# A change to a kernel

A Trainium2 kernel in Tile. Each change is traced through the code before it is run; then its result is given, and at the end why.

## The inputs

From the reference program:

~~~python
D_MODEL = 1024
BATCH = 1
SEQ = 1024
DEPTH = 2
CHUNK = 64
Q_BLOCK = 128
NORM_EPS = 1e-6
MLA_HEADS = 4
MLA_Q_RANK = 256
MLA_KV_RANK = 128
MLA_NOPE = 128
MLA_ROPE = 64
MLA_V = 128
MLA_WIDTH = MLA_HEADS * MLA_V
ROPE_THETA = 10000.0
SSD_HEADS = 8
SSD_HEAD_DIM = 64
SSD_WIDTH = SSD_HEADS * SSD_HEAD_DIM
SSD_GROUPS = 2
SSD_STATE = 128
SSD_CONV = 4
SSD_XBC = SSD_WIDTH + 2 * SSD_GROUPS * SSD_STATE
RWKV_HEADS = 8
RWKV_HEAD_DIM = 64
RWKV_WIDTH = RWKV_HEADS * RWKV_HEAD_DIM
DECAY_LORA = 64
ICLR_LORA = 64
DECAY_SCALE = 0.606531
GN_EPS = 64e-5
D_MIX = MLA_WIDTH + SSD_WIDTH + RWKV_WIDTH
IN_SPLIT_SIZES = (MLA_Q_RANK, MLA_KV_RANK, MLA_ROPE, MLA_WIDTH,
                  SSD_WIDTH, SSD_XBC, SSD_HEADS,
                  RWKV_WIDTH, RWKV_WIDTH, RWKV_WIDTH, DECAY_LORA, ICLR_LORA, RWKV_WIDTH)
D_IN = (MLA_Q_RANK + MLA_KV_RANK + MLA_ROPE + MLA_WIDTH + SSD_WIDTH + SSD_XBC + SSD_HEADS
        + 3 * RWKV_WIDTH + DECAY_LORA + ICLR_LORA + RWKV_WIDTH)
~~~

The reference program's inputs, by name, type and shape:

~~~text
x: float32 [1, 1024, 1024]
c: float32 [1, 1024]
positions: int32 [1, 1024]
ada_w: float32 [2, 1024, 3072]
ada_b: float32 [2, 3072]
norm_w: float32 [2, 1024]
w_in: float32 [2, 1024, 4680]
q_norm_w: float32 [2, 256]
w_uq: float32 [2, 256, 768]
kv_norm_w: float32 [2, 128]
w_ukv: float32 [2, 128, 1024]
conv_w: float32 [2, 4, 1024]
conv_b: float32 [2, 1024]
dt_bias: float32 [2, 8]
a_log: float32 [2, 8]
d_skip: float32 [2, 8]
ssd_norm_w: float32 [2, 512]
mu_rkv: float32 [2, 3, 512]
mu_w: float32 [2, 64]
mu_a: float32 [2, 64]
w0: float32 [2, 512]
w_lora_b: float32 [2, 64, 512]
a0: float32 [2, 512]
a_lora_b: float32 [2, 64, 512]
k_k: float32 [2, 512]
k_a: float32 [2, 512]
r_k: float32 [2, 8, 64]
lnx_w: float32 [2, 512]
lnx_b: float32 [2, 512]
w_out: float32 [2, 1536, 1024]
final_norm_w: float32 [1024]
~~~

## The kernel

This version passes the check below. Parts that the changes do not touch are left out, as marked.

~~~python
from contextlib import ExitStack
import concourse.bass as bass
import concourse.tile as tile
from concourse import bass_utils, mybir
from concourse._compat import with_exitstack
F32 = mybir.dt.float32
F32R = mybir.dt.float32r
I32 = mybir.dt.int32
AF = mybir.ActivationFunctionType
ALU = mybir.AluOpType
AX = mybir.AxisListType
L = 2
P = 128
KT = 8
HT = 512
NEG = -3.0e38
EPS = 1e-6
GN_EPS = 64e-5
DECAY = 0.606531
T_WA = 0
T_R, T_K, T_V, T_G = 1, 5, 9, 13
T_XBC = 17
T_KD = 25
T_Z = 26
T_Q = 30
T_KV = 32
T_GM = 33
N_TILES = 37
PP_NORM, PP_MUR, PP_MUK, PP_MUV, PP_MUWA = 0, 8, 12, 16, 20
PP_W0, PP_A0, PP_KK, PP_KA, PP_RK = 21, 25, 29, 33, 37
PP_LNW, PP_LNB, PP_SNW = 41, 45, 49
PP_CB, PP_CW = 53, 61
PP_QN, PP_KVN, PP_ADAB = 93, 95, 96
PP_DTB, PP_ALOG, PP_DSK, PP_FN = 120, 128, 136, 144
NPP = 152
C_ID, C_MD, C_SM, C_BO, C_ON, C_IF, C_SG, C_W0, C_S4 = 0, 128, 256, 768, 896, 1024, 1025, 1026, 1282
NCST = 1286
N_H2, N_RT, N_RI, N_RQ, N_RL, N_CT, N_WR, N_WL, N_WH, N_B2 = 18, 6, 2, 2, 3, 4, 3, 3, 3, 21
N_BK, N_GG, N_BX, N_AR, N_BM, N_TT, N_RV = 1, 4, 2, 1, 3, 2, 2
RW_T = 0
PS_BX = "ra"
FT = "mf"
FV = 6
NQ = 1
HG = 9
PS_TI = "ch"
PSB = dict(ra=1, ch=1, mf=2, tf=1, sc=2, pv=1)
PR_A, PR_B, PR_E, PR_H, PR_W, PR_F, PR_C, PR_D = 1000000, 1000000, 3000000, 3000000, 3000000, 0, 0, 3000000
ORDER = (T_WA, T_R, T_K, T_V, T_KD, T_XBC, T_XBC + 1, T_XBC + 4, T_XBC + 6, T_G, T_R + 1, T_K + 1, T_V + 1,
         T_XBC + 2, T_XBC + 3, T_XBC + 5, T_XBC + 7, T_Z, T_Z + 1, T_Z + 2, T_Z + 3, T_Q, T_Q + 1, T_KV, T_G + 1,
         T_R + 2, T_K + 2, T_V + 2, T_GM, T_GM + 1, T_G + 2, T_R + 3, T_K + 3, T_V + 3, T_GM + 2, T_GM + 3, T_G + 3)
HALO = set(range(T_WA, T_G)) | set(range(T_XBC, T_XBC + 8))
@with_exitstack
def hybrid_layers_kernel(ctx: ExitStack, tc: tile.TileContext, A, out, taps=None):
    nc = tc.nc
    taps = taps or {}
    V, S, G, PE, SP = nc.vector, nc.scalar, nc.gpsimd, nc.tensor, nc.sync
    mark = taps.get("_mark", lambda x: None)
    if "_wrap" in taps:
        V, S, G, PE, SP = (taps["_wrap"](x) for x in (V, S, G, PE, SP))
    TQ, AL, AS, BL, BM, BS, EQ = SP, S, S, S, SP, S, SP
    cpool = ctx.enter_context(tc.tile_pool(name="cpool", bufs=1))
    lpool = ctx.enter_context(tc.tile_pool(name="lpool", bufs=1))
    sm = ctx.enter_context(tc.tile_pool(name="sm", bufs=3))
    wp = ctx.enter_context(tc.tile_pool(name="wp", bufs=N_WH))
    hp = ctx.enter_context(tc.tile_pool(name="hp", bufs=N_H2))
    rup = ctx.enter_context(tc.tile_pool(name="rup", bufs=2))
    rkp = ctx.enter_context(tc.tile_pool(name="rkp", bufs=2))
    rtp = ctx.enter_context(tc.tile_pool(name="rtp", bufs=N_RT))
    rip = ctx.enter_context(tc.tile_pool(name="rip", bufs=N_RI))
    ctp = ctx.enter_context(tc.tile_pool(name="ctp", bufs=N_CT))
    rlp = ctx.enter_context(tc.tile_pool(name="rlp", bufs=N_RL))
    rqp = ctx.enter_context(tc.tile_pool(name="rqp", bufs=N_RQ))
    bp = ctx.enter_context(tc.tile_pool(name="bp", bufs=N_B2))
    dr = ctx.enter_context(tc.tile_pool(name="dr", bufs=2, space=bass.MemoryType.DRAM))
    ps = ctx.enter_context(tc.tile_pool(name="ps", bufs=2, space=bass.MemoryType.PSUM))
    ctr = [0]
    def nm(s):
        ctr[0] += 1
        return f"{s}{ctr[0]}"
    def mk(pool, tag, dshape, bufs=None):
        def f(shape=dshape, dt=F32):
            if bufs:
                return pool.tile(list(shape), dt, name=nm(tag), tag=tag, bufs=bufs)
            return pool.tile(list(shape), dt, name=nm(tag), tag=tag)
        return f
    h2 = mk(hp, "h2", (P, HT))
    bk = mk(lpool, "bk", (P, 1024), N_BK)
    gg = mk(rup, "gg", (P, 1024), N_GG)
    bx = mk(rup, "bx", (P, 1024), N_BX)
    ru = bx
    rk_ = mk(lpool, "wa", (P, HT), 1)
    ar = mk(rkp, "ar", (P, HT), N_AR)
    bm = mk(rkp, "bm", (P, HT), N_BM)
    tt = mk(rkp, "tt", (P, HT), N_TT)
    rv = mk(rkp, "rv", (P, HT), N_RV)
    rt = mk(rtp, "rt", (P, HT))
    ct = mk(ctp, "ct", (P, HT))
    ri = mk(rip, "ri", (P, HT + 3))
    rl = mk(rlp, "rl", (P, HT))
    rq = mk(rqp, "rq", (P, 256))
    b2 = mk(bp, "b2", (P, HT))
    def s1(n, tag=None, bufs=None):
        if bufs:
            return sm.tile([P, n], F32, name=nm("s"), tag=tag or f"s{n}", bufs=bufs)
        return sm.tile([P, n], F32, name=nm("s"), tag=tag or f"s{n}")
    def bank(tag):
        return ps.tile([P, HT], F32, name=nm("ps"), tag=tag, bufs=PSB[tag])
    def mm(o, lhsT, rhs, start=True, stop=True):
        PE.matmul(o, lhsT, rhs, start=start, stop=stop)
    def f32(ap):
        return ap.bitcast(F32)
    def bc(ap, axis, n):
        u = ap.unsqueeze(axis)
        shp = list(u.shape)
        shp[axis] = n
        return u.broadcast_to(shp)
    def hs_(e):
        return slice(64 * e, 64 * e + 64)
    cst = cpool.tile([P, NCST], F32, name="cst")
    SP.dma_start(cst, A["cst"])
    ident = cst[:, C_ID:C_ID + 128]
    mD = cst[:, C_MD:C_MD + 128]
# ... lines 124 to 129 left out
    nhalf = cpool.tile([P, 8], F32, name="nhalf")
    V.memset(nhalf, -0.5)
    cact = cpool.tile([P, KT], F32, name="cact")
    craw = s1(8)
    SP.dma_start(craw, A["c"])
    cth = s1(8)
    S.activation(cth, craw, AF.Tanh, scale=0.5)
    V.scalar_tensor_tensor(cth, cth, 1.0, craw, op0=ALU.add, op1=ALU.mult)
    V.tensor_scalar(cact, cth, 0.5, None, op0=ALU.mult)
    rope_d = dr.tile([2, 2, P, HT], F32, name="rope_d", bufs=1)
    def make_rope(hf):
        mark("rope0")
        pos_i = b2((P, HT), I32)
        SP.dma_start(pos_i, A["positions"][HT * hf:HT * hf + HT].partition_broadcast(P))
        pos = b2()
        V.tensor_copy(pos, pos_i)
        V.tensor_scalar(pos, pos, cst[:, C_IF:C_IF + 1], None, op0=ALU.mult)
        kk = b2()
        V.tensor_scalar(kk, pos, 0.15915494309189535, 12582912.0, op0=ALU.mult, op1=ALU.add)
# ... lines 149 to 153 left out
        V.tensor_scalar(cc, pos, 1.5707963267948966, None, op0=ALU.add)
        V.tensor_scalar(kk, cc, 3.141592653589793, None, op0=ALU.is_gt)
# ... lines 156 to 159 left out
        V.tensor_scalar(pos, pos, cst[:, C_SG:C_SG + 1], None, op0=ALU.mult)
        SP.dma_start(rope_d[0, hf], cc)
        SP.dma_start(rope_d[1, hf], pos)
    def split_w(src, n=HT):
        raw = wp.tile([P, HT], F32, name=nm("wr"), tag="wr", bufs=N_WR)
        hi = wp.tile([P, HT], F32R, name=nm("wh"), tag="wh")
        lo = wp.tile([P, HT], F32R, name=nm("wl"), tag="wl", bufs=N_WL)
        srcs = src if isinstance(src, list) else [(raw[:, 0:n], src)]
        with tc.high_priority(offset=PR_D):
            for dst, ap in srcs:
                SP.dma_start(dst if not callable(dst) else dst(raw), ap)
        with tc.high_priority(offset=PR_W):
            S.activation(hi[:, 0:n], raw[:, 0:n], AF.Copy)
            G.tensor_tensor(lo[:, 0:n], raw[:, 0:n], f32(hi[:, 0:n]), op=ALU.subtract)
        return hi, lo
    def colsum(acc, o, tag):
        pst = bank(tag)
        nj = o.shape[1]
        for j in range(nj):
            PE.transpose(pst[:, 128 * j:128 * j + 128], acc[:, 128 * j:128 * j + 128], ident)
        V.tensor_reduce(o, pst[:, 0:128 * nj].rearrange("p (j t) -> p j t", j=nj), axis=AX.X, op=ALU.add)
    def rms_fin(acc, mean_scale, eps, tag="tf", rtag=None, nj=4):
        r = s1(4, rtag or "rms" + tag, 2)[:, 0:nj]
        colsum(acc, r, tag)
        V.tensor_scalar(r, r, mean_scale, eps, op0=ALU.mult, op1=ALU.add)
        G.tensor_tensor(r, r, nhalf[:, 0:nj], op=ALU.pow)
        return r
    def rows_bcast(r, tag):
        pb = bank(tag)
        for j in range(r.shape[1]):
            PE.transpose(pb[:, 128 * j:128 * j + 128], r[:, j:j + 1].broadcast_to([P, P]), ident)
        return pb
    def layer_params(l):
        mark("params")
        pp = lpool.tile([P, NPP], F32, name=nm("pp"), tag="pp", bufs=2)
        SP.dma_start(pp, A["pp"][l])
        dp = lpool.tile([P, 96], F32, name=nm("dp"), tag="dp", bufs=2)
        d = {"_n": 0}
        def put(key, n, fn):
            o = d["_n"]
            ap = dp[:, o:o + n]
            fn(ap)
            d["_n"] = o + n
            d[key] = ap
        put("om", 13, lambda o: V.tensor_scalar(o, pp[:, PP_MUR:PP_MUR + 13], -1.0, 1.0, op0=ALU.mult, op1=ALU.add))
        put("w0a0h", 8, lambda o: V.tensor_scalar(o, pp[:, PP_W0:PP_W0 + 8], 0.5, None, op0=ALU.mult))
        put("kkh", 4, lambda o: V.tensor_scalar(o, pp[:, PP_KK:PP_KK + 4], 0.5, None, op0=ALU.mult))
        put("nkk", 4, lambda o: V.tensor_scalar(o, pp[:, PP_KK:PP_KK + 4], -1.0, None, op0=ALU.mult))
        put("kah", 4, lambda o: V.tensor_scalar(o, pp[:, PP_KA:PP_KA + 4], 0.5, None, op0=ALU.mult))
        put("omka", 4, lambda o: V.tensor_scalar(o, pp[:, PP_KA:PP_KA + 4], -0.5, 1.0, op0=ALU.mult, op1=ALU.add))
        put("cvh", 40, lambda o: V.tensor_scalar(o, pp[:, PP_CB:PP_CB + 40], 0.5, None, op0=ALU.mult))
        def aexp(o):
            S.activation(o, pp[:, PP_ALOG:PP_ALOG + 8], AF.Exp)
            V.tensor_scalar(o, o, -1.0, None, op0=ALU.mult)
        put("a", 8, aexp)
        d["pp"] = pp
        lora = lpool.tile([P, HT], F32, name=nm("lora"), tag="lora")
        SP.dma_start(lora, A["lora"][l])
        d["lora"] = lora
        d["halo"] = lpool.tile([P, 3 * T_Z], F32, name=nm("halo"), tag="halo")
        G.memset(d["halo"], 0.0)
        d["md"] = lpool.tile([P, 24], F32, name=nm("md"), tag="md", bufs=2)
        d["B"], d["A"], d["gate"] = d["md"][:, 0:8], d["md"][:, 8:16], d["md"][:, 16:24]
        d["St"] = lpool.tile([P, 4, 64], F32, name=nm("Srk"), tag="Srk")
        d["Sg"] = [lpool.tile([P, 256], F32, name=nm("Sg"), tag=f"Sg{g}") for g in range(2)]
        d["kn"] = [[dr.tile([P, HT], F32, name=nm("kn"), tag=f"kn{b}{h}") for h in range(4)] for b in range(2)]
        d["vv"] = [dr.tile([4, P, HT], F32, name=nm("vv"), tag=f"vv{b}") for b in range(2)]
        d["kpc"] = dr.tile([64, HT], F32, name=nm("kpc"), tag="kpc")
        return d
    def ada(l, d, m, g, alloc, acca, ahead=1):
        raws = []
        def fetch():
            if len(raws) < KT:
                t = alloc()[:, 0:HT]
                SP.dma_start(t, A["ada"][l, m, len(raws), :, HT * g:HT * g + HT])
                raws.append(t)
        for _ in range(ahead):
            fetch()
        for kt in range(KT):
            mark("ada")
            fetch()
            if kt == 0:
                acc = acca()[:, 0:HT]
            with tc.high_priority(offset=PR_E):
                if kt == 0:
                    V.tensor_scalar(acc, raws[kt], cact[:, 0:1], None, op0=ALU.mult)
                else:
                    V.scalar_tensor_tensor(acc, raws[kt], cact[:, kt:kt + 1], acc, op0=ALU.mult, op1=ALU.add)
            yield
        yield
        mark("ada")
        o = d["md"][:, 8 * m + 4 * g:8 * m + 4 * g + 4]
        colsum(acc, o, "mf")
        V.tensor_tensor(o, o, d["pp"][:, PP_ADAB + 8 * m + 4 * g:PP_ADAB + 8 * m + 4 * g + 4], op=ALU.add)
        if m == 1:
            V.scalar_tensor_tensor(o, o, 1.0, d["pp"][:, PP_NORM + 4 * g:PP_NORM + 4 * g + 4], op0=ALU.add, op1=ALU.mult)
    def aca():
        return lpool.tile([P, HT], F32, name=nm("ac"), tag="ac")
    def stat_ahead(x_d, sl, st):
        def load_x(kt):
            t = ct()
            SP.dma_start(t, x_d[:, kt, sl])
            return t
        mark("h")
        nxt = load_x(0)
        for kt in range(KT):
            mark("h")
            t, nxt = nxt, (load_x(kt + 1) if kt + 1 < KT else None)
            if kt == 0:
                acc = aca()
            with tc.high_priority(offset=PR_E):
                S.activation(acc if kt == 0 else t, t, AF.Square)
                if kt > 0:
                    V.tensor_tensor(acc, acc, t, op=ALU.add)
            yield
        yield
        mark("h")
        st.append(rms_fin(acc, 1.0 / 1024, EPS, "mf", rtag="rstat"))
    def rms_rows(xs, mean_scale, alloc, tag, eng):
        acc = alloc()
        S.activation(acc, xs[0], AF.Square)
        for x in xs[1:]:
            sq = alloc()
            S.activation(sq, x, AF.Square)
            eng.tensor_tensor(acc, acc, sq, op=ALU.add)
        return rows_bcast(rms_fin(acc, mean_scale, EPS, tag), tag)
    def make_h(d, xs, st):
        mark("h")
        pre = st.pop(0) if st else None
        r = None if pre is None else rows_bcast(pre, "mf")
        hh, hl = [], []
        for kt in range(KT):
            a, b, t = h2(dt=F32R), h2(dt=F32R), xs[kt]
            sa, sb = d["A"][:, kt:kt + 1], d["B"][:, kt:kt + 1]
            if r is not None:
                V.scalar_tensor_tensor(t, t, sa, r, op0=ALU.mult, op1=ALU.mult)
            else:
                V.tensor_scalar(t, t, sa, None, op0=ALU.mult)
            S.activation(a, t, AF.Identity, bias=sb)
            if kt % HG == HG - 1:
                G.tensor_scalar(t, t, sb, None, op0=ALU.add)
                G.tensor_tensor(b, t, f32(a), op=ALU.subtract)
            else:
                V.scalar_tensor_tensor(b, t, sb, f32(a), op0=ALU.add, op1=ALU.subtract)
            hh.append(a)
            hl.append(b)
        return hh, hl
    def stat_add(src, f, acc):
        n = src.shape[1]
        t = acc if f == 0 else ct()
        S.activation(t[:, 0:n], src, AF.Square)
        if f > 0:
            (V if f >= FV else G).tensor_tensor(acc[:, 0:n], acc[:, 0:n], t[:, 0:n], op=ALU.add)
    def proj(pst, wh, wl, xh, xl, ks, w0=0, first=True, last=True):
        n = 3 * len(ks)
        i = 0
        for j, kt in enumerate(ks):
            ws = slice(w0 + 128 * j, w0 + 128 * j + 128)
            for w, x in ((wh, xh), (wh, xl), (wl, xh)):
                mm(pst, w[:, ws], x[kt], start=(first and i == 0), stop=(last and i == n - 1))
                i += 1
    def inproj(l, d, ti, H, U):
        mark("inproj")
        pst = bank("mf")
        for g in range(2):
            wh, wl = split_w(A["w_in"][l, ti, :, HT * g:HT * g + HT])
            proj(pst, wh, wl, H[0], H[1], range(4 * g, 4 * g + 4), first=(g == 0), last=(g == 1))
        mark("evac")
        st = ct((P, HT + 3))
        U[ti] = dr.tile([P, HT + 3], F32, name=nm("U"), tag=f"U{ti}")
        if ti in HALO:
            ha = d["halo"][:, 3 * ti:3 * ti + 3]
            G.tensor_copy(st[:, 0:3], ha)
        with tc.high_priority(offset=PR_E):
            S.activation(st[:, 3:HT + 3], pst, AF.Copy)
        if ti in HALO:
            G.tensor_copy(ha, st[:, HT:HT + 3])
            EQ.dma_start(U[ti], st)
        else:
            EQ.dma_start(U[ti][:, 3:HT + 3], st[:, 3:HT + 3])
    def load(U, ti, alloc):
        t = alloc()
        (AL if alloc is rl else BL).dma_start(t, U[ti][:, 3:HT + 3])
        return t
    def silu2(x, dst, alloc):
        th = alloc()
        S.activation(th, x, AF.Tanh, scale=0.5)
        V.scalar_tensor_tensor(dst, th, 1.0, x, op0=ALU.add, op1=ALU.mult)
    def shifted(src, d, muc, omc, alloc):
        raw, o = ri(), alloc()
        AL.dma_start(raw, src)
        S.activation(o, raw[:, 3:HT + 3], AF.Identity, scale=d["om"][:, omc:omc + 1])
        V.scalar_tensor_tensor(o, raw[:, 2:HT + 2], d["pp"][:, muc:muc + 1], o, op0=ALU.mult, op1=ALU.add)
        return o
    def rwkv_in(d, U):
        wa = shifted(U[T_WA], d, PP_MUWA, 12, rk_)
        S.activation(wa[0:64], wa[0:64], AF.Tanh)
        return wa
    def c8(ap):
        return ap.rearrange("p (c t) -> p c t", c=8)
    def rwkv_a1(d, U, p, wa):
        pp = d["pp"]
        mark("rprep")
        r = shifted(U[T_R + p], d, PP_MUR + p, p, rt)
        k = shifted(U[T_K + p], d, PP_MUK + p, 4 + p, rt)
        v = shifted(U[T_V + p], d, PP_MUV + p, 8 + p, rv)
        fs = slice(128 * p, 128 * p + 128)
        pw = bank("ra")
        mm(pw, d["lora"][0:64, fs], wa[0:64])
        lw = rt()
        S.activation(lw, pw, AF.Tanh, scale=0.5, bias=d["w0a0h"][:, p:p + 1])
        pa = bank("ra")
        mm(pa, d["lora"][64:128, fs], wa[64:128])
        th = rt()
        S.activation(th, pa, AF.Tanh, scale=0.5, bias=d["w0a0h"][:, 4 + p:5 + p])
        G.tensor_scalar(lw, lw, -0.5 * DECAY, -0.5 * DECAY, op0=ALU.mult, op1=ALU.add)
        V.tensor_tensor_scan(lw, smask, lw, 0.0, op0=ALU.mult, op1=ALU.add)
        Pt = rt((P, 8, 65))
        V.memset(Pt[:, :, 0:1], 1.0)
        S.activation(Pt[:, :, 1:65], c8(lw), AF.Exp)
        iP = rt()
        S.activation(iP, lw, AF.Exp, scale=-1.0)
        sq = lw
        S.activation(sq, k, AF.Square, scale=pp[:, PP_KK + p:PP_KK + p + 1])
        m = rt()
        G.tensor_scalar(m, th, d["kah"][:, p:p + 1], d["omka"][:, p:p + 1], op0=ALU.mult, op1=ALU.add)
        V.tensor_scalar(th, th, d["kkh"][:, p:p + 1], d["kkh"][:, p:p + 1], op0=ALU.mult, op1=ALU.add)
        V.tensor_tensor(m, m, k, op=ALU.mult)
        V.tensor_tensor(th, th, k, op=ALU.mult)
        PC = s1(8, "PC", 4)
        V.tensor_copy(PC, Pt[:, :, 64])
        pq = bank("ra")
        mm(pq[0:2, :], bones[:, 0:128:64], sq)
        S.activation(sq[0:2], pq[0:2], AF.Copy)
        qd = dr.tile([4, 8, 32], F32, name=nm("qd"), tag="qd")
        for e in range(2):
            qv = sq[e:e + 1].rearrange("o (c b t) -> o c b t", c=8, b=2)
            for b in range(2):
                AS.dma_start(qd[2 * e + b].unsqueeze(0), qv[:, :, b])
        return dict(r=r, k=k, v=v, th=th, m=m, Pt=Pt, iP=iP, PC=PC, qd=qd)
    def rwkv_a2(d, p, u):
# ... lines 401 to 403 left out
        BK = bk((P, 8, 2, 64))
# ... lines 405 to 414 left out
        for e in range(2):
            hs, ks = hs_(e), hs_(1 - e)
            for g in range(2):
                cs = slice(4 * g, 4 * g + 4)
                pD = bank("ra")
                pDv = pD.rearrange("p (c t) -> p c t", c=4)
                for c in range(4):
                    mm(pDv[:, c], BK[hs, 4 * g + c].rearrange("p a t -> p (a t)"),
                       Ge[e][hs, 4 * g + c].rearrange("p a t -> p (a t)"))
                S.activation(Ar[hs, cs], pDv[hs, :, 0:64], AF.Copy)
                V.tensor_tensor(Bm[hs, cs], pDv[hs, :, 64:128], bc(minc[hs], 1, 4), op=ALU.mult)
                V.tensor_tensor(Ge[e][ks, cs].rearrange("p c a t -> p c (a t)"), pDv[ks],
                                bc(mD[ks], 1, 4), op=ALU.mult)
        V.scalar_tensor_tensor(r, r, pp[:, PP_RK + p:PP_RK + p + 1], m, op0=ALU.mult, op1=ALU.mult)
        pbn = bank("ra")
        mm(pbn, bones, r)
        V.tensor_tensor(r, pbn, v, op=ALU.mult)
        u["sp"] = dr.tile([P, HT], F32, name=nm("sp"), tag="sp", bufs=3)
        AS.dma_start(u["sp"], r)
        u.update(BK=BK, G=Ge, Ar=Ar, Bm=Bm)
    def rwkv_bx(u):
        mark("rprep")
        BK, v = u["BK"], u["v"]
        BT = bx((P, 8, 128))
        for g in range(2):
            pT = bank(PS_BX)
            for c in range(4):
                PE.transpose(pT[:, 128 * c:128 * c + 128], BK[:, 4 * g + c].rearrange("p a t -> p (a t)"), ident)
            S.activation(BT[:, 4 * g:4 * g + 4], pT.rearrange("p (c t) -> p c t", c=4), AF.Copy)
        X = bx((P, 8, 128))
        pT = bank(PS_BX)
# ... lines 446 to 448 left out
        for e in range(2):
            for par in range(2):
                src = pTv[hs_(par), :, hs_(e)]
                S.activation(X[hs_(1 - e), par::2, hs_(e)], src, AF.Copy)
        u.update(BT=BT, X=X)
    def tinv_a(u):
        mark("tinv")
        Ar, qd = u["Ar"], u["qd"]
        ad = dr.tile([4, 8, 32, 32], F32, name=nm("ad"), tag="ad")
# ... lines 458 to 461 left out
        Q = lpool.tile([P, 32, 32], F32, name=nm("Q"), tag="Q")
# ... lines 463 to 474 left out
        V.tensor_tensor(Q, Q, bc(iq, 1, 32), op=ALU.mult)
        W = rq((P, 32, 8))
        S.activation(W.rearrange("p t m -> p (t m)"), w0c, AF.Copy)
        tmp = rqp.tile([P, 2, 256], F32, name=nm("tmp"), tag="tmp", bufs=1)
        for k in range(31):
# ... lines 480 to 483 left out
        TT = rq((P, 8, 32))
        V.tensor_tensor(TT, W.rearrange("p t m -> p m t"), bc(iqs, 2, 32), op=ALU.mult)
        td = dr.tile([32, 8, 4, 32], F32, name=nm("td"), tag="td")
        for s in range(4):
            TQ.dma_start(td[:, :, s], TT[32 * s:32 * s + 32])
        T = tt((P, 8, 64))
# ... lines 490 to 516 left out
    def chain(d, u, hf, p):
# ... lines 518 to 526 left out
        for c in range(8):
# ... lines 528 to 538 left out
            Z = s1(64, "Z", 2)
# ... lines 540 to 560 left out
    def tail(d, p, u, Y, yd, U):
# ... lines 562 to 564 left out
        V.tensor_reduce(mu, Y, axis=AX.X, op=ALU.add)
        V.tensor_scalar(mu, mu, -1.0 / 64, None, op0=ALU.mult)
        V.tensor_tensor(Y, Y, bc(mu, 2, 64), op=ALU.add)
        sq = rl((P, 8, 64))
        S.activation(sq, Y, AF.Square)
        rs = s1(8, "rs")
        V.tensor_reduce(rs, sq, axis=AX.X, op=ALU.add)
        V.tensor_scalar(rs, rs, 1.0 / 64, GN_EPS, op0=ALU.mult, op1=ALU.add)
        G.tensor_tensor(rs, rs, nhalf, op=ALU.pow)
        V.tensor_tensor(Y, Y, bc(rs, 2, 64), op=ALU.mult)
# ... lines 575 to 577 left out
        YT = sq.rearrange("p c t -> p (c t)")
# ... lines 579 to 590 left out
    def rwkv(d, U, hf, yd):
        wa = rwkv_in(d, U)
        us = [None] * 5
        def t_ab(p):
            tinv_a(us[p])
            tinv_b(us[p])
# ... lines 597 to 599 left out
        for p in range(4):
# ... lines 601 to 607 left out
            Y = chain(d, us[p], hf, p)
# ... lines 609 to 615 left out
    def ssd_dt(d, dtT):
# ... lines 617 to 619 left out
        pst = bank("tf")
        for j in range(4):
            PE.transpose(pst[:, 8 * j:8 * j + 8], dtT[64:72, 128 * j:128 * j + 128], ident[64:72, 64:72])
        sp = sm.tile([P, 8, 32], F32, name=nm("dts"), tag="dts", bufs=1)
        xx, u, z, z2, q, dt, dA, ac = (sp[:, i] for i in range(8))
        def v4(ap):
            return ap.rearrange("p (j h) -> p j h", j=4)
        V.tensor_tensor(v4(xx), v4(pst[:, 0:32]), bc(pp[:, PP_DTB:PP_DTB + 8], 1, 4), op=ALU.add)
        V.scalar_tensor_tensor(u, xx, -1.0, xx, op0=ALU.mult, op1=ALU.max)
        S.activation(u, u, AF.Exp, scale=-1.0)
        V.tensor_scalar(z, u, 2.0, None, op0=ALU.add)
        V.reciprocal(z, z)
        V.tensor_tensor(z, z, u, op=ALU.mult)
        V.tensor_tensor(z2, z, z, op=ALU.mult)
# ... lines 634 to 636 left out
        V.scalar_tensor_tensor(q, q, 1.0, z, op0=ALU.add, op1=ALU.mult)
        V.tensor_scalar(xx, xx, 0.0, None, op0=ALU.max)
        V.scalar_tensor_tensor(dt, q, 2.0, xx, op0=ALU.mult, op1=ALU.add)
        V.tensor_tensor(v4(dA), v4(dt), bc(d["a"], 1, 4), op=ALU.mult)
        pst = bank("tf")
        PE.transpose(pst[0:32, 0:128], dA, ident)
        aT = sm.tile([P, 128], F32, name=nm("aT"), tag="aT", bufs=1)
# ... lines 644 to 646 left out
        accd = dr.tile([32, 128], F32, name=nm("accd"), tag="accd")
        aed = dr.tile([1, 64], F32, name=nm("aed"), tag="aed")
        BM.dma_start(accd, aT[0:32])
        BM.dma_start(aed.rearrange("o (a b) -> (o a) b", b=2), ae[0:32])
        pst = bank("tf")
# ... lines 652 to 654 left out
        cd = sm.tile([P, 4, 8, 2], F32, name=nm("cd"), tag="cd", bufs=1)
# ... lines 656 to 660 left out
    def conv(src, d, fi):
        xr, acc = b2((P, HT + 3)), b2()
        BL.dma_start(xr, src)
        cw = [d["cvh"][:, 8 + 4 * fi + j:9 + 4 * fi + j] for j in range(4)]
        S.activation(acc, xr[:, 3:HT + 3], AF.Identity, scale=cw[3], bias=d["cvh"][:, fi:fi + 1])
        for j in range(3):
            V.scalar_tensor_tensor(acc, xr[:, j:j + HT], cw[j], acc, op0=ALU.mult, op1=ALU.add)
        S.activation(xr[:, 0:HT], acc, AF.Tanh)
        V.scalar_tensor_tensor(acc, xr[:, 0:HT], 1.0, acc, op0=ALU.add, op1=ALU.mult)
        return acc
# ... lines 671 to 802 left out
    def split(src_ap, hi, lo, scale=1.0, eng=None):
        S.activation(hi, src_ap, AF.Copy, scale=scale)
        if scale == 1.0:
            (eng or V).tensor_tensor(lo, src_ap, f32(hi), op=ALU.subtract)
        else:
            V.scalar_tensor_tensor(lo, src_ap, scale, f32(hi), op0=ALU.mult, op1=ALU.subtract)
# ... lines 809 to 813 left out
        sq = []
# ... lines 815 to 821 left out
        V.tensor_tensor(sq[0], sq[0], sq[1], op=ALU.add)
        r = rms_fin(sq[0], 1.0 / 256, EPS)
        V.tensor_scalar(m["sq"], r, 192.0 ** -0.5, None, op0=ALU.mult)
# ... lines 825 to 830 left out
    def split_b(src):
        raw, hi, lo = b2(), b2(dt=F32R), b2(dt=F32R)
        BL.dma_start(raw, src)
        S.activation(hi, raw, AF.Copy)
        V.tensor_tensor(lo, raw, f32(hi), op=ALU.subtract)
        return hi, lo
    def spill(pst, dst):
        t = b2()
        S.activation(t, pst, AF.Copy)
        BS.dma_start(dst, t)
    def rope_key(raw, K):
        S.activation(K[0:64], raw[0:64], AF.Copy)
        V.tensor_tensor(K[64:128], raw[0:64], f32(K[0:64]), op=ALU.subtract)
    def mla_proj(l, d, U, hf, m):
# ... lines 845 to 851 left out
        K = m["K"] = [b2(dt=F32R) for _ in range(hf + 1)]
# ... lines 853 to 859 left out
        wh, wl = split_b(A["w_rope"][l])
# ... lines 861 to 874 left out
        wh, wl = split_b(A["w_k"][l])
# ... lines 876 to 879 left out
        wh, wl = split_b(A["w_v"][l])
# ... lines 881 to 887 left out
    def mla(l, d, U, hf, m, yd):
        K = m["K"]
        for h in range(4):
            mark("mlaload")
            def fetch(src, view=None):
                raw, hi, lo = b2(), b2(dt=F32R), b2(dt=F32R)
                BL.dma_start(raw if view is None else view(raw), src)
                split(raw, hi, lo, eng=V)
                return hi, lo
# ... lines 897 to 905 left out
            for b in range(hf + 1):
                vh[b], vl[b] = fetch(d["vv"][b][:, :, 128 * h:128 * h + 128].rearrange("j p c -> p j c"),
                                     lambda r: r.rearrange("p (j c) -> p j c", j=4))
            mark("attn")
            for qp in range(2):
                nk = 2 * (qp + 2 * hf) + 2
                Ps = [[], []]
                rs = s1(2, "rsm")
                for a in range(2):
                    qb = 2 * qp + a
# ... lines 916 to 920 left out
                    for b in range(nb):
                        w = min(HT, n - HT * b)
                        ks = slice(0, w)
                        pst = bank("sc")
                        o = pst[:, 0:w]
                        mm(o, qh[:, qs], kh[b][:, ks], stop=False)
# ... lines 927 to 932 left out
                        V.tensor_reduce(mx[:, b:b + 1], o, axis=AX.X, op=ALU.max)
                        banks.append((pst, w))
                    sc = m["sq"][:, qb:qb + 1]
                    nbias = s1(1, "nbias")
                    if nb == 2:
                        V.tensor_tensor(mx[:, 0:1], mx[:, 0:1], mx[:, 1:2], op=ALU.max)
                    V.scalar_tensor_tensor(nbias, mx[:, 0:1], -1.0, sc, op0=ALU.mult, op1=ALU.mult)
                    sums = s1(2, "sums")
                    for b, (pst, w) in enumerate(banks):
                        pt = b2()
                        S.activation(pt[:, 0:w], pst[:, 0:w], AF.Exp, scale=sc, bias=nbias, accum_out=sums[:, b:b + 1])
                        Ps[a].append((pt, w))
                    if nb == 2:
                        V.tensor_tensor(sums[:, 0:1], sums[:, 0:1], sums[:, 1:2], op=ALU.add)
                    V.reciprocal(rs[:, a:a + 1], sums[:, 0:1])
                rsd = dr.tile([1, 256], F32, name=nm("rsd"), tag="rsd")
                BM.dma_start(rsd[0].rearrange("(a p) -> p a", a=2), rs)
                gt, gu, rb = (sm.tile([P, 256], F32, name=nm("gt"), tag=f"gt{i}", bufs=1) for i in range(3))
                BL.dma_start(gt, U[T_GM + h][:, 3 + 256 * qp:259 + 256 * qp])
# ... lines 952 to 954 left out
                G.tensor_tensor(gt, gt, rb, op=ALU.mult)
                pav = bank("pv")
                for k in range(0, nk, 2):
                    pT = bank("tf")
                    last = k == nk - 2
                    for kk in range(2):
                        for a in range(2):
                            if last and kk == 1 and a == 0:
                                continue
                            pt = Ps[a][(k + kk) // 4][0]
# ... lines 965 to 967 left out
                    ph, pl = b2(dt=F32R), b2(dt=F32R)
                    if last:
                        for cs in (slice(0, 256), slice(384, 512)):
                            split(pT[:, cs], ph[:, cs], pl[:, cs])
                    else:
                        split(pT, ph, pl)
                    for kk in range(2):
                        a0 = 128 if (last and kk == 1) else 0
                        cs = slice(256 * kk + a0, 256 * kk + 256)
                        o = pav[:, a0:256]
                        st, en = (k + kk == 0), (last and kk == 1)
                        vt, vc = (k + kk) // 4, slice(128 * ((k + kk) % 4), 128 * ((k + kk) % 4) + 128)
                        mm(o, vh[vt][:, vc], ph[:, cs], start=st, stop=False)
                        mm(o, vh[vt][:, vc], pl[:, cs], start=False, stop=False)
                        mm(o, vl[vt][:, vc], ph[:, cs], start=False, stop=en)
                V.tensor_tensor(gt, gt, pav[:, 0:256], op=ALU.mult)
                BS.dma_start(yd[0][h][:, 256 * qp:256 * qp + 256], gt)
    def rope_apply(src, n, cos, sin, tmp):
        sw = b2()
        for b in range(n // 64):
            S.activation(sw[64 * b:64 * b + 32], src[64 * b + 32:64 * b + 64], AF.Copy)
            S.activation(sw[64 * b + 32:64 * b + 64], src[64 * b:64 * b + 32], AF.Copy)
        V.tensor_tensor(tmp[0:n], src[0:n], cos[0:n], op=ALU.mult)
        V.tensor_tensor(sw[0:n], sw[0:n], sin[0:n], op=ALU.mult)
        V.tensor_tensor(tmp[0:n], tmp[0:n], sw[0:n], op=ALU.add)
    def y_split(yd, br, kt, ts=slice(0, HT)):
        n = ts.stop - ts.start
        t, a, b = ct(), h2(dt=F32R), h2(dt=F32R)
        with tc.high_priority(offset=PR_D):
            SP.dma_start(t[:, 0:n], yd[br][kt][:, ts])
        with tc.high_priority(offset=PR_W):
            split(t[:, 0:n], a[:, 0:n], b[:, 0:n], scale=1.0 if br == 1 else 0.5, eng=G)
        return a, b
    def outproj(l, d, x_in, yd, sl, store, order=((1, 4), (0, 4), (2, 4)), spread=iter(()), st=None):
        xo = []
        for i, (br, nk) in enumerate(order):
            mark("ysplit")
            yh, yl = zip(*(y_split(yd, br, kt) for kt in range(nk)))
            for j in range(4):
                for n in range(2):
                    mark("outproj")
                    f = 2 * j + n
                    wh, wl = split_w(A["w_out"][l, br, j, :, HT * n:HT * n + 128 * nk], 128 * nk)
                    if i == 0:
                        t = h2()
                        with tc.high_priority(offset=PR_D):
                            SP.dma_start(t, x_in[:, f, sl])
                        xo.append(t)
                    pst = bank("mf")
                    with tc.high_priority(offset=PR_C):
                        proj(pst, wh, wl, yh, yl, range(nk))
                    with tc.high_priority(offset=PR_E):
                        V.scalar_tensor_tensor(xo[f], pst, d["gate"][:, f:f + 1], xo[f], op0=ALU.mult, op1=ALU.add)
                    if i == 2:
                        if store is not None:
                            SP.dma_start(store[:, f, sl], xo[f])
                        if st is not None:
                            mark("h")
                            with tc.high_priority(offset=PR_H):
                                if f == 0:
                                    acc = ct()
                                stat_add(xo[f], f, acc)
                                if f == KT - 1:
                                    st.append(rms_fin(acc, 1.0 / 1024, EPS, FT, "rmsf"))
                    if i < 2 or n == 0:
                        next(spread, None)
        return xo
    def outproj_last(l, d, yd, xo, ts):
        n = ts.stop - ts.start
        mark("ysplit")
        ys = [[t[:, 0:n] for t in y_split(yd, br, 3, ts)] for br in (2, 0)]
        mark("outproj")
        for j in range(4):
            src = [((lambda i: lambda r: r.rearrange("p (n s c) -> p n s c", n=2, s=2)[:, :, i])(i),
                    A["w_out"][l, br, j].rearrange("p (n c) -> p n c", n=2)[:, :, 384:512]) for i, br in enumerate((2, 0))]
            wh, wl = split_w(src)
            for q in range(2):
                f = 2 * j + q
                pst = bank("mf")
                proj(pst[:, 0:n], wh, wl, [y[0] for y in ys], [y[1] for y in ys], range(2), w0=256 * q)
                with tc.high_priority(offset=PR_E):
                    V.scalar_tensor_tensor(xo[f][:, ts], pst[:, 0:n], d["gate"][:, f:f + 1], xo[f][:, ts],
                                           op0=ALU.mult, op1=ALU.add)
    def final(d, xo, hf, ts=slice(0, HT)):
        mark("final")
        n = ts.stop - ts.start
        nj = n // 128
        acc = ct()
        for f in range(KT):
            stat_add(xo[f][:, ts], f, acc)
        pb = rows_bcast(rms_fin(acc, 1.0 / 1024, EPS, FT, "rmsf", nj), FT)
        rs = ct()
        S.activation(rs[:, 0:n], pb[:, 0:n], AF.Copy)
        for kt in range(KT):
            t = xo[kt][:, ts]
            w = d["pp"][:, PP_FN + kt:PP_FN + kt + 1]
            if kt % 4 == 3:
                G.tensor_tensor(t, t, rs[:, 0:n], op=ALU.mult)
                S.activation(t, t, AF.Identity, scale=w)
            else:
                V.scalar_tensor_tensor(t, t, w, pb[:, 0:n], op0=ALU.mult, op1=ALU.mult)
            (SP if kt % 2 else S).dma_start(out[:, kt, HT * hf + ts.start:HT * hf + ts.stop], t)
    def chained(*gs):
        for g in gs:
            yield from g
    def half(hf):
        return slice(HT * hf, HT * hf + HT)
    xd = [A["x"]] + [dr.tile([P, KT, 1024], F32, name=nm("x_d"), bufs=1) for _ in range(L - 1)]
    ds, yds = {}, {}
    def ru512():
        return ru()[:, 0:HT]
    def dense(i, spread):
        l, hf = i // 2, i % 2
        d = ds[l]
        if l == 0:
            mark("h")
            xs = []
            for kt in range(KT):
                t = h2()
                with tc.high_priority(offset=PR_D):
                    SP.dma_start(t, A["x"][:, kt, half(hf)])
                xs.append(t)
            if hf == 0:
                r = rms_rows(xs, 1.0 / 1024, ru512, "mf", V)
                for x in xs:
                    V.tensor_tensor(x, x, r, op=ALU.mult)
                stats.append(None)
                for g in range(2):
                    for m in (1, 0):
                        for _ in ada(0, d, m, g, rt, ru, 4):
                            pass
        else:
            xs = outproj(l - 1, ds[l - 1], xd[l - 1], yds[i - 2], half(hf), xd[l], spread=spread, st=stats)
            for _ in spread:
                pass
        with tc.high_priority(offset=PR_H):
            H = make_h(d, xs, stats)
        U = {}
        for ti in ORDER:
            inproj(l, d, ti, H, U)
            next(spread, None)
        return U
    def consumers(i, U):
        l, hf = i // 2, i % 2
        d = ds[l]
        yd = yds[i] = [[dr.tile([P, HT], F32, name=nm("yd"), tag=f"yd{br}{p}") for p in range(4)] for br in range(3)]
        yd[1] = dr.tile([4, P, HT], F32, name=nm("yd"), tag="yd1")
        with tc.high_priority(offset=PR_A):
            rwkv(d, U, hf, yd)
        with tc.high_priority(offset=PR_B):
            ssd(d, U, hf, yd)
            if l == 0:
                make_rope(hf)
            m = dict(U=U)
            mla_latent(d, U, m)
            m["qn"] = [dr.tile([P, HT], F32, name=nm("qn"), tag=f"qn{h}") for h in range(4)]
            m["qr"] = [dr.tile([64, HT], F32, name=nm("qr"), tag=f"qr{h}") for h in range(4)]
            mla_proj(l, d, U, hf, m)
            mla(l, d, U, hf, m, yd)
        if f"yd{l}" in taps:
            for br in range(3):
                for p in range(4):
                    SP.dma_start(taps[f"yd{l}"][br, p, :, half(hf)], yd[br][p])
    ds[0] = layer_params(0)
    stats = []
    spread = chained(iter([None] * 8), stat_ahead(A["x"], half(1), stats), *(ada(0, ds[0], 2, g, ct, aca) for g in range(2)))
    for i in range(2 * L):
        l, hf = i // 2, i % 2
        if hf == 1 and l + 1 < L:
            ds[l + 1] = layer_params(l + 1)
            spread = chained(spread, *(ada(l + 1, ds[l + 1], m, g, ct, aca) for m in (1, 0, 2) for g in range(2)))
        U = dense(i, spread)
        consumers(i, U)
    last = L - 1
    xo = outproj(last, ds[last], xd[last], yds[2 * L - 2], half(0), None)
    final(ds[last], xo, 0)
    xo = outproj(last, ds[last], xd[last], yds[2 * L - 1], half(1), None, ((1, 4), (2, 3), (0, 3)))
    for q in range(NQ):
        ts = slice(HT // NQ * q, HT // NQ * q + HT // NQ)
        outproj_last(last, ds[last], yds[2 * L - 1], xo, ts)
        final(ds[last], xo, 1, ts)
_OFF = dict(q_lat=0, kv_lat=256, k_pe=384, g_mla=448, z=960, xbc=1472, dt=2496, r=2504, k=3016, v=3528,
            w_lo=4040, a_lo=4104, g_rwkv=4168)
def _layout(i):
    import numpy as np
    f = np.float32
    i = {k: np.asarray(v) for k, v in i.items()}
    a = {}
    a["x"] = i["x"][0].T.reshape(8, 128, 1024).transpose(1, 0, 2)
    a["c"] = i["c"][0].reshape(8, 128).T
    a["positions"] = i["positions"][0]
    a["ada"] = i["ada_w"].reshape(2, 8, 128, 3, 1024).transpose(0, 3, 1, 2, 4)
    cols = [np.arange(4040, 4168)]
    for base in ("r", "k", "v", "g_rwkv"):
# ... lines 1162 to 1167 left out
    cols += [np.arange(128) + _OFF["g_mla"] + 128 * p for p in range(4)]
    wpad = np.concatenate([i["w_in"], np.zeros((2, 1024, 1), f)], axis=2)
    w = wpad[:, :, np.stack(cols).reshape(-1)]
    w = w.reshape(2, 8, 128, N_TILES, 128).transpose(0, 3, 2, 1, 4)
    a["w_in"] = w.reshape(2, N_TILES, 128, 1024)
    wo = i["w_out"].reshape(2, 3, 4, 128, 4, 2, 128).transpose(0, 1, 4, 3, 5, 2, 6)
    a["w_out"] = wo.reshape(2, 3, 4, 128, 1024)
# ... lines 1175 to 1181 left out
    def t(x):
        return x.reshape(2, -1, 128).transpose(0, 2, 1)
    def rep(x):
        return np.broadcast_to(x[:, None, :], (2, 128, 8))
# ... lines 1186 to 1210 left out
def kernel(**inputs):
# ... lines 1212 to 1218 left out
    for name, a in _layout(inputs).items():
        arrays[f"in_{name}_dram"] = a
        args[name] = nc.dram_tensor(f"in_{name}_dram", a.shape, _mybir.dt.from_np(a.dtype), kind="ExternalInput").ap()
    out = nc.dram_tensor("out_0_dram", (128, 8, 1024), _mybir.dt.from_np(_np.dtype("float32")), kind="ExternalOutput").ap()
    with _tile.TileContext(nc) as tc:
        hybrid_layers_kernel(tc, args, out)
    r = _run(nc, [arrays], core_ids=[0])
# ... lines 1226 to 1228 left out
~~~

## The check

Each version is built for the chip and then run in the instruction-level simulator with its race detector on. The run must end, and the outputs must be finite and agree with the reference within bounds. A version can fail by a data race, a semaphore race, a deadlock, NaN or inf, wrong values, a read of memory that it has not written, or a refusal by the build. The simulator fills memory that was never written with NaN and refuses most reads of bytes that still belong to an earlier tile. Tile gives a tile its slot at its first write; tiles of one tag take their slots in the order in which the code first writes them, while other ready work may be reordered; a deadlock over slots is found when the kernel is built. The race detector takes semaphore waits and drains, with what follows from them, as order. Queue order serves between TensorE's matmuls and transposes, except in the row-tile case below; on another engine it does not order a compute instruction's write after an earlier compute instruction's read, whatever the distance. It also counts as data races, when nothing orders them, two engines on one PSUM bank and 32-partition quadrant, reads included; two matmuls from different row tiles of one tiling mode into one bank and quadrant; and two Pool instructions in which different Q7 cores both read or both write the same 16 partitions, the cores being counted from each operand's start partition. A wait on an engine's compute instruction covers its earlier compute instructions. Most reads of SBUF or PSUM bytes last written under another tensor's name are refused, padding included.

## Change 1, to the kernel above

~~~diff
--- before.py
+++ after.py
@@ -43,6 +43,7 @@
 FV = 6
 NQ = 1
 HG = 9
+FIRST = ("mf", "mf", "sc", "sc", "pv", "tf")
 PS_TI = "ch"
 PSB = dict(ra=1, ch=1, mf=2, tf=1, sc=2, pv=1)
 PR_A, PR_B, PR_E, PR_H, PR_W, PR_F, PR_C, PR_D = 1000000, 1000000, 3000000, 3000000, 3000000, 0, 0, 3000000
@@ -226,28 +227,29 @@
         d["vv"] = [dr.tile([4, P, HT], F32, name=nm("vv"), tag=f"vv{b}") for b in range(2)]
         d["kpc"] = dr.tile([64, HT], F32, name=nm("kpc"), tag="kpc")
         return d
-    def ada(l, d, m, g, alloc, acca, ahead=1):
-        raws = []
-        def fetch():
-            if len(raws) < KT:
-                t = alloc()[:, 0:HT]
-                SP.dma_start(t, A["ada"][l, m, len(raws), :, HT * g:HT * g + HT])
-                raws.append(t)
-        for _ in range(ahead):
-            fetch()
+    def ada(l, d, m, g, alloc, acca):
+        def fetch(kt):
+            t = alloc()[:, 0:HT]
+            SP.dma_start(t, A["ada"][l, m, kt, :, HT * g:HT * g + HT])
+            return t
+        nxt = fetch(0)
         for kt in range(KT):
             mark("ada")
-            fetch()
+            raw, nxt = nxt, (fetch(kt + 1) if kt + 1 < KT else None)
             if kt == 0:
                 acc = acca()[:, 0:HT]
             with tc.high_priority(offset=PR_E):
-                if kt == 0:
-                    V.tensor_scalar(acc, raws[kt], cact[:, 0:1], None, op0=ALU.mult)
-                else:
-                    V.scalar_tensor_tensor(acc, raws[kt], cact[:, kt:kt + 1], acc, op0=ALU.mult, op1=ALU.add)
+                ada_acc(acc, raw, kt)
             yield
         yield
         mark("ada")
+        ada_end(d, m, g, acc)
+    def ada_acc(acc, raw, kt):
+        if kt == 0:
+            V.tensor_scalar(acc, raw, cact[:, 0:1], None, op0=ALU.mult)
+        else:
+            V.scalar_tensor_tensor(acc, raw, cact[:, kt:kt + 1], acc, op0=ALU.mult, op1=ALU.add)
+    def ada_end(d, m, g, acc):
         o = d["md"][:, 8 * m + 4 * g:8 * m + 4 * g + 4]
         colsum(acc, o, "mf")
         V.tensor_tensor(o, o, d["pp"][:, PP_ADAB + 8 * m + 4 * g:PP_ADAB + 8 * m + 4 * g + 4], op=ALU.add)
@@ -283,12 +285,11 @@
             S.activation(sq, x, AF.Square)
             eng.tensor_tensor(acc, acc, sq, op=ALU.add)
         return rows_bcast(rms_fin(acc, mean_scale, EPS, tag), tag)
-    def make_h(d, xs, st):
+    def make_h(d, xs, st, H, kts):
         mark("h")
         pre = st.pop(0) if st else None
         r = None if pre is None else rows_bcast(pre, "mf")
-        hh, hl = [], []
-        for kt in range(KT):
+        for kt in kts:
             a, b, t = h2(dt=F32R), h2(dt=F32R), xs[kt]
             sa, sb = d["A"][:, kt:kt + 1], d["B"][:, kt:kt + 1]
             if r is not None:
@@ -301,9 +302,8 @@
                 G.tensor_tensor(b, t, f32(a), op=ALU.subtract)
             else:
                 V.scalar_tensor_tensor(b, t, sb, f32(a), op0=ALU.add, op1=ALU.subtract)
-            hh.append(a)
-            hl.append(b)
-        return hh, hl
+            H[0].append(a)
+            H[1].append(b)
     def stat_add(src, f, acc):
         n = src.shape[1]
         t = acc if f == 0 else ct()
@@ -318,12 +318,17 @@
             for w, x in ((wh, xh), (wh, xl), (wl, xh)):
                 mm(pst, w[:, ws], x[kt], start=(first and i == 0), stop=(last and i == n - 1))
                 i += 1
+    def inproj_part(l, ti, H, pst, g):
+        mark("inproj")
+        wh, wl = split_w(A["w_in"][l, ti, :, HT * g:HT * g + HT])
+        proj(pst, wh, wl, H[0], H[1], range(4 * g, 4 * g + 4), first=(g == 0), last=(g == 1))
     def inproj(l, d, ti, H, U):
         mark("inproj")
         pst = bank("mf")
         for g in range(2):
-            wh, wl = split_w(A["w_in"][l, ti, :, HT * g:HT * g + HT])
-            proj(pst, wh, wl, H[0], H[1], range(4 * g, 4 * g + 4), first=(g == 0), last=(g == 1))
+            inproj_part(l, ti, H, pst, g)
+        evac(d, ti, pst, U)
+    def evac(d, ti, pst, U):
         mark("evac")
         st = ct((P, HT + 3))
         U[ti] = dr.tile([P, HT + 3], F32, name=nm("U"), tag=f"U{ti}")
@@ -1076,34 +1081,76 @@
     ds, yds = {}, {}
     def ru512():
         return ru()[:, 0:HT]
+    def startup(d, H, U):
+        def ada_load(m, g):
+            ts = []
+            for kt in range(KT):
+                t = b2()
+                with tc.high_priority(offset=PR_D):
+                    SP.dma_start(t, A["ada"][0, m, kt, :, HT * g:HT * g + HT])
+                ts.append(t)
+            return ts
+        def ada_sum(m, g, raws):
+            mark("ada")
+            acc = ru512()
+            with tc.high_priority(offset=PR_E):
+                for kt in range(KT):
+                    ada_acc(acc, raws[kt], kt)
+                ada_end(d, m, g, acc)
+        mark("ada")
+        raws = {(1, 0): ada_load(1, 0)}
+        xs = x_load(0)
+        raws[0, 0] = ada_load(0, 0)
+        ada_sum(1, 0, raws[1, 0])
+        mark("h")
+        acc, sq, rs = b2(), b2(), b2()
+        S.activation(acc, xs[0], AF.Square)
+        for x in xs[1:]:
+            S.activation(sq, x, AF.Square)
+            V.tensor_tensor(acc, acc, sq, op=ALU.add)
+        S.activation(rs, rows_bcast(rms_fin(acc, 1.0 / 1024, EPS, "mf"), "mf"), AF.Copy)
+        for x in xs:
+            G.tensor_tensor(x, x, rs, op=ALU.mult)
+        ada_sum(0, 0, raws[0, 0])
+        raws = [(m, ada_load(m, 1)) for m in (1, 0)]
+        psts = [bank(t) for t in FIRST]
+        for g in range(2):
+            if g == 1:
+                for m, t in raws:
+                    ada_sum(m, 1, t)
+            with tc.high_priority(offset=PR_H):
+                make_h(d, xs, [], H, range(4 * g, 4 * g + 4))
+            for ti, pst in zip(ORDER, psts):
+                inproj_part(0, ti, H, pst, g)
+                if g == 1:
+                    evac(d, ti, pst, U)
+        return len(FIRST)
+    def x_load(hf):
+        mark("h")
+        xs = []
+        for kt in range(KT):
+            t = h2()
+            with tc.high_priority(offset=PR_D):
+                SP.dma_start(t, A["x"][:, kt, half(hf)])
+            xs.append(t)
+        return xs
     def dense(i, spread):
         l, hf = i // 2, i % 2
         d = ds[l]
-        if l == 0:
-            mark("h")
-            xs = []
-            for kt in range(KT):
-                t = h2()
-                with tc.high_priority(offset=PR_D):
-                    SP.dma_start(t, A["x"][:, kt, half(hf)])
-                xs.append(t)
-            if hf == 0:
-                r = rms_rows(xs, 1.0 / 1024, ru512, "mf", V)
-                for x in xs:
-                    V.tensor_tensor(x, x, r, op=ALU.mult)
-                stats.append(None)
-                for g in range(2):
-                    for m in (1, 0):
-                        for _ in ada(0, d, m, g, rt, ru, 4):
-                            pass
+        H, U = ([], []), {}
+        done = 0
+        if i == 0:
+            done = startup(d, H, U)
         else:
-            xs = outproj(l - 1, ds[l - 1], xd[l - 1], yds[i - 2], half(hf), xd[l], spread=spread, st=stats)
-            for _ in spread:
-                pass
-        with tc.high_priority(offset=PR_H):
-            H = make_h(d, xs, stats)
-        U = {}
-        for ti in ORDER:
+            if l == 0:
+                xs = x_load(hf)
+            else:
+                xs = outproj(l - 1, ds[l - 1], xd[l - 1], yds[i - 2], half(hf), xd[l], spread=spread, st=stats)
+                for _ in spread:
+                    pass
+            with tc.high_priority(offset=PR_H):
+                make_h(d, xs, stats, H, range(KT))
+        for ti in ORDER[done:]:
             inproj(l, d, ti, H, U)
             next(spread, None)
         return U
@@ -1130,7 +1177,7 @@
                     SP.dma_start(taps[f"yd{l}"][br, p, :, half(hf)], yd[br][p])
     ds[0] = layer_params(0)
     stats = []
-    spread = chained(iter([None] * 8), stat_ahead(A["x"], half(1), stats), *(ada(0, ds[0], 2, g, ct, aca) for g in range(2)))
+    spread = chained(stat_ahead(A["x"], half(1), stats), *(ada(0, ds[0], 2, g, ct, aca) for g in range(2)))
     for i in range(2 * L):
         l, hf = i // 2, i % 2
         if hf == 1 and l + 1 < L:
~~~

### Trace

1. The hunks in order.
 - `FIRST` names six PSUM tags: mf, mf, sc, sc, pv, tf. `PSB` is unchanged: ra 1, ch 1, mf 2, tf 1, sc 2, pv 1, which is 8 banks.
 - `ada` loses `ahead`; its arithmetic moves to `ada_acc`, and its closing colsum on "mf" and bias adds move to `ada_end`.
 - `make_h` takes `H` and `kts` and appends to two lists.
 - `inproj` is split into `inproj_part` (one g) and `evac`.
 - `startup` is new: b2 tiles for raw ada weights, bx accumulators, h2 tiles for x and h, and six open projection banks.
 - `x_load` holds the old x loads.
 - `dense` calls `startup` for i == 0 and continues with `ORDER[done:]`.
 - `spread` loses eight leading empty steps.

2. `ada`, first, middle and last trip. `nxt = fetch(0)`. At kt = 0, raw is tile 0 and tile 1 is fetched. At kt = 4, raw is tile 4 and tile 5 is fetched. At kt = 7, raw is tile 7 and nothing is fetched. Two ct tiles are live at most, against N_CT = 4. `acca()` is taken at kt = 0 and `ada_acc` with kt = 0 writes it before any accumulation. The arithmetic is unchanged.

3. Is the spread exhausted early enough, with eight steps gone and 37 − 6 = 31 `next` calls in i = 0? `stat_ahead` yields 8 + 1 = 9 times, and each `ada` also yields 9. Call 10 runs `rms_fin`, appends the statistic, and reaches the first ada yield. There are 27 yields in all, so call 28 completes both. 31 ≥ 28, so `stats` holds one entry before `make_h` of i = 1, and the gate columns 16..23 of md are written before the first outproj of layer 0. In i = 0, `make_h` receives `[]`, so `pre` is None and no statistic is popped. The old `stats.append(None)` is replaced consistently.

4. b2 slots, N_B2 = 21. `ada_load(1, 0)` takes 8 and `ada_load(0, 0)` takes 8, giving 16. `acc, sq, rs` make 19. Then `ada_load(1, 1)` and `ada_load(0, 1)` want 16 more: 2 are free, 8 come back after `ada_sum(1, 0, ...)`, and the other 6 come from the (0, 0) set and acc/sq/rs, whose readers are all earlier in the code. No b2 load waits on a later reader.

5. h2 slots, N_H2 = 18. x takes 8 and `make_h` over 0..3 takes 8, giving 16. For kt = 4 two free slots serve. For kt = 5 the slots of xs[0] and xs[1] serve, for kt = 6 those of xs[2] and xs[3], and for kt = 7 those of xs[4] and xs[5]. Each was last read by an earlier `make_h` trip. This tag closes.

6. Operands. `G.tensor_tensor(x, x, rs, op=ALU.mult)` reads `rs`, a b2 tile in SBUF that ScalarE copied from the bank, so Pool never touches PSUM. `acc` is written by the Square of xs[0] before it is added to, and `sq` is written before each read. `ru512()` gives the first 512 columns of a bx tile, and `ada_acc` kt = 0 writes all 512. The bx tag has 2 slots, and each accumulator dies at its colsum, so four in sequence pass.

7. Values in g = 0. `ada_sum(1, 0, ...)` writes md columns 8..11 and `ada_sum(0, 0, ...)` writes columns 0..3. `make_h` with kts 0..3 reads `d["A"][:, 0..3]`, columns 8..11, and `d["B"][:, 0..3]`, columns 0..3. All were written. For g = 1, kts 4..7 read columns 12..15 and 4..7, which only `ada_sum(1, 1)` and `ada_sum(0, 1)` write.

8. PSUM before the open groups. The colsum of (1, 0), the colsum in `rms_fin`, the bank of `rows_bcast` and the colsum of (0, 0) each take one mf bank. Each is read by VectorE or ScalarE and ends there. Two slots suffice so far.

9. Open groups, g = 0. `psts = [bank(t) for t in FIRST]` takes no slot yet, since a slot comes at the first write. `inproj_part(0, ti, H, pst, 0)` then writes each with `first=True, last=False`. psts[0] and psts[1] occupy both mf slots, psts[2] and [3] both sc slots, psts[4] pv and psts[5] tf. Each group owns its bank, so no `first_mm` clears another's bits; as the Trainium skill's PSUM page says, that flag clears one bank over the written quadrants only. `evac` runs only under `if g == 1`, so after g = 0 all six tiles are still live, with a second half of accumulation and a ScalarE read ahead.

10. What does g = 1 need first? `ada_sum(m, 1, t)` calls `ada_end`, which calls `colsum(acc, o, "mf")`, and there `pst = bank(tag)` is written by `PE.transpose(pst[:, 128 * j:...], ...)`. This is a third mf tile while `mf=2`. Its first write comes in code after the first writes of psts[0] and psts[1], so it waits for one of them to be released.

11. Can either be released without that colsum? psts[0] is released after `S.activation(st[:, 3:HT + 3], pst, AF.Copy)` in `evac`, which follows `inproj_part(..., g=1)`. Those matmuls use `x[kt]` for kt 4..7, appended by `make_h(d, xs, [], H, range(4, 8))`. At kt = 4, `V.tensor_scalar(t, t, sa, ...)` reads md column 12, and `o` for m = 1, g = 1 is columns 8 + 4 = 12..15, written by `V.tensor_reduce` from exactly the waiting bank. psts[1] has the same tail. The circle is: colsum bank → release of psts[0] → g = 1 matmuls → H[4] → A[:, 4] → colsum bank.

12. Could high priority open the circle by letting the (1, 1) colsum run before the g = 0 matmuls? `ada_sum` sits under `PR_E`, and its inputs could be ready early. Tiles of one tag, however, are first written in code order, and both mf psts precede this one. Priority cannot move its first write ahead. The free tags ra and ch do not help, because `ada_end` names "mf" literally.

13. Remaining places. After `startup`, `ORDER[6:]` with ordinary `inproj` is complete, and U gets all 37 entries. In i ≥ 1 `make_h` over `range(KT)` matches the old body. `evac` for T_WA, T_R, T_K, T_V, T_KD and T_XBC touches separate halo columns after the memset. SBUF does not grow, since no pool or buffer count changes. The omitted parts of rwkv, ssd and mla are not altered.

14. Weighing. Only one fault was found, and it holds on every schedule: three mf tiles must be live together with two slots, and the third one's result is needed to finish the first two. A slot cycle like this is found when the kernel is built, before any simulated value or race. The forecast is a deadlock over the mf slots at the first g = 1 `ada_sum`.

Verdict before the run: it deadlocks (chance of passing: 3 in 100).

### Result

The version deadlocked.

~~~text
DeadlockException: Deadlock detected!
Tile tt636_2961 (needed by I-2962, InstMemset from kernel.py::495) is waiting for a slot of tag 'tt' of pool 'rkp' (bufs=2); all of that tag's slots are held by tt508_2238, tt553_2492.
Tile halo1203_5347 (needed by I-5348, InstMemset from kernel.py::221) is waiting for a slot of tag 'halo' of pool 'lpool' (bufs=1); all of that tag's slots are held by halo7_126.
Tile lora1202_5345 (needed by I-5346, InstDMACopy from kernel.py::218) is waiting for a slot of tag 'lora' of pool 'lpool' (bufs=1); all of that tag's slots are held by lora6_124.
Tile ps106_440 (needed by I-441, InstMatmult from kernel.py::180) is waiting for a slot of tag 'mf' of pool 'ps' (bufs=2); all of that tag's slots are held by ps73_297, ps74_298.
Tile wh133_557 (needed by I-560, InstActivation from kernel.py::173) is waiting for a slot of tag 'wh' of pool 'wp' (bufs=3); all of that tag's slots are held by wh118_485, wh123_509, wh128_533.
Tile wr148_627 (needed by I-630, InstDMACopy from kernel.py::171) is waiting for a slot of tag 'wr' of pool 'wp' (bufs=3); all of that tag's slots are held by wr132_556, wr137_580, wr142_602.
If the tiles on a line above must be live at the same time, raise bufs= for their tag or give some of them another tag.
  line 1270, in kernel: with _tile.TileContext(nc) as tc:
~~~

## Trying a fix

Step 11 found this fault: ps106_440 is the waiting colsum bank, and ps73_297 and ps74_298 are psts[0] and psts[1] on the two mf slots. The sums of startup need a bank outside FIRST; ch has one and is idle there.

~~~diff
--- before.py
+++ after.py
@@ -250,7 +250,7 @@
         else:
             V.scalar_tensor_tensor(acc, raw, cact[:, kt:kt + 1], acc, op0=ALU.mult, op1=ALU.add)
-    def ada_end(d, m, g, acc):
+    def ada_end(d, m, g, acc, tag="mf"):
         o = d["md"][:, 8 * m + 4 * g:8 * m + 4 * g + 4]
-        colsum(acc, o, "mf")
+        colsum(acc, o, tag)
         V.tensor_tensor(o, o, d["pp"][:, PP_ADAB + 8 * m + 4 * g:PP_ADAB + 8 * m + 4 * g + 4], op=ALU.add)
         if m == 1:
@@ -1097,5 +1097,5 @@
                 for kt in range(KT):
                     ada_acc(acc, raws[kt], kt)
-                ada_end(d, m, g, acc)
+                ada_end(d, m, g, acc, "ch")
         mark("ada")
         raws = {(1, 0): ada_load(1, 0)}
~~~

The four startup sums take the single ch bank in turn, and each frees it at its tensor_reduce, so the columns for kt 4..7 no longer wait on an open group. PSUM stays at 8 banks. Later users of ch follow in code. Taken in code order, the h2, b2 and bx tiles of startup fit their 18, 21 and 2 slots. A race or wrong value hidden by the deadlock remains possible, but none shows in the printed lines. Chance of passing: 91 in 100.

The patched version passed the check.

The run confirms that the four startup sums fit the single ch bank, the two of g = 1 while the six groups are open; the patched version was not run on a chip. The patch cures the fault without closing the groups early or raising a count. All four sums now share one slot, and the (1, 0) and (0, 0) sums, which the two mf slots already served, moved too, although the fault did not require it. No run tested that part alone.

## Why change 1 failed

Two rules of Tile decide: a slot returns only after the last use of its tile, and tiles of one tag are first written in code order. A bank whose result feeds the work that closes an open group therefore cannot wait for that group's slot.

In the kernel before the change, the four layer-0 `ada` sums that `make_h` needs came before any projection bank opened, and `inproj` finished both halves of a tile together.

On a chip. The build stops while the instructions are being ordered, so no program exists and nothing reaches a chip.

The trace in hindsight. The forecast was right. Steps 9 to 12 decided it, and they hold; step 12 rightly excludes priority as a way out.

A statement in step 13 is false, without weight for the verdict: it says that `evac` for T_KD touches halo columns, but T_KD is 25 and `HALO` holds 0..12 and 17..24, so that tile takes the branch without a halo. The other five use separate columns.

The recounts hold: 27 yields, call 28 finishing them, against 31 calls; 19 b2 tiles before the last 16 loads, against 21 slots; 16 h2 tiles before kt = 4, against 18 slots; six open banks.

The failing build says nothing about values or races. The patched version, which keeps this `startup` structure, passed, so the check found no other fault behind the doubts closed in steps 3 to 7 and 13.

To carry over. When accumulation banks are left open across a phase, list every PSUM tile first written before they close, helpers with a fixed tag included. Check whether any of them shares an exhausted tag and feeds the work that closes the banks.
